# A change to a kernel

A Trainium2 kernel in raw Bass. Each change is traced through the code before it is run; then its result is given, and at the end why.

## The inputs

From the reference program:

~~~python
D_MODEL = 1024
BATCH = 1
SEQ = 256
DEPTH = 2
DEC_BATCH = 8
DEC_SEQ = 4
PAST_LEN = 2048
PAGE_SIZE = 128
SSD_HEAD_DIM = 64
SSD_INNER = D_MODEL
SSD_HEADS = SSD_INNER // SSD_HEAD_DIM
SSD_GROUPS = 2
SSD_HPG = SSD_HEADS // SSD_GROUPS
SSD_STATE = 128
SSD_CONV = 4
SSD_CHUNK = 128
SSD_CONV_DIM = SSD_INNER + 2 * SSD_GROUPS * SSD_STATE
SSD_IN = SSD_INNER + SSD_CONV_DIM + SSD_HEADS
RWKV_HEAD_DIM = 64
RWKV_DIM = D_MODEL
RWKV_HEADS = RWKV_DIM // RWKV_HEAD_DIM
RWKV_DECAY_LORA = 64
RWKV_A_LORA = 64
RWKV_GATE_LORA = 128
RWKV_IN = 3 * RWKV_DIM + RWKV_DECAY_LORA + RWKV_A_LORA + RWKV_GATE_LORA
RWKV_LN_EPS = 64e-5
MLA_HEADS = 8
MLA_NOPE = 128
MLA_ROPE = 64
MLA_QK = MLA_NOPE + MLA_ROPE
MLA_V = 128
MLA_Q_RANK = 512
MLA_KV_RANK = 256
MLA_IN = MLA_Q_RANK + MLA_KV_RANK + MLA_ROPE
MLA_OUT = MLA_HEADS * MLA_V
ROPE_BASE = 10000.0
Q_BLOCK = 128
IN_DIM = SSD_IN + RWKV_IN + MLA_IN
N_BRANCH = 3
D_FF = 2816
FFN_CONV = 3
NORM_EPS = 1e-6
~~~

The reference program's inputs, by name, type and shape:

~~~text
x_prompt: float32 [1, 256, 1024]
x_sample: float32 [8, 4, 1024]
cache_kv_latent: float32 [2, 160, 128, 256]
cache_k_rope: float32 [2, 160, 128, 64]
page_table: int32 [8, 16]
state_ssm: float32 [2, 8, 16, 64, 128]
state_ssm_conv: float32 [2, 8, 3, 1536]
state_rwkv: float32 [2, 8, 16, 64, 64]
state_rwkv_shift: float32 [2, 8, 3328]
state_ffn_conv: float32 [2, 8, 2, 5632]
norm_mix_g: float32 [2, 1024]
w_in: float32 [2, 1024, 6736]
ssd_conv_w: float32 [2, 4, 1536]
ssd_conv_b: float32 [2, 1536]
ssd_dt_bias: float32 [2, 16]
ssd_a_log: float32 [2, 16]
ssd_d: float32 [2, 16]
ssd_norm_g: float32 [2, 1024]
rwkv_shift_mu: float32 [2, 3328]
rwkv_w0: float32 [2, 1024]
rwkv_w_up: float32 [2, 64, 1024]
rwkv_a0: float32 [2, 1024]
rwkv_a_up: float32 [2, 64, 1024]
rwkv_g_up: float32 [2, 128, 1024]
rwkv_k_k: float32 [2, 1024]
rwkv_k_a: float32 [2, 1024]
rwkv_r_k: float32 [2, 16, 64]
rwkv_ln_g: float32 [2, 1024]
rwkv_ln_b: float32 [2, 1024]
mla_q_a_g: float32 [2, 512]
mla_w_q_b: float32 [2, 512, 8, 192]
mla_kv_a_g: float32 [2, 256]
mla_w_kb: float32 [2, 256, 8, 128]
mla_w_vb: float32 [2, 256, 8, 128]
mla_q_norm_g: float32 [2, 192]
mla_k_norm_g: float32 [2, 192]
w_gate: float32 [2, 1024, 3072]
b_gate: float32 [2, 3072]
w_o_ssd: float32 [2, 1024, 1024]
w_o_rwkv: float32 [2, 1024, 1024]
w_o_mla: float32 [2, 1024, 1024]
w_out: float32 [2, 1024, 1024]
norm_ffn_g: float32 [2, 1024]
ffn_w_up: float32 [2, 1024, 5632]
ffn_conv_w: float32 [2, 3, 5632]
ffn_conv_b: float32 [2, 5632]
ffn_w_down: float32 [2, 2816, 1024]
~~~

## The kernel

This version passes the check below. Parts that the changes do not touch are left out, as marked.

~~~python
from contextlib import ExitStack
import numpy as np
import concourse.bass as bass
from concourse import mybir
F32 = mybir.dt.float32
I32 = mybir.dt.int32
F32R = mybir.dt.float32r
ALU = mybir.AluOpType
ACT = mybir.ActivationFunctionType
AX = mybir.AxisListType
ds = bass.ds
P = 128
# ... lines 13 to 16 left out
NB = 8
# ... lines 18 to 20 left out
TOK = [(0, 128), (128, 128), (SEQ, NSAM)]
PAGES = 16
# ... lines 23 to 29 left out
HEADS, NOPE, ROPE, QRANK, KVRANK = 8, 128, 64, 512, 256
# ... lines 31 to 38 left out
CH = 64
RING = 3
BANK = 512
# ... lines 42 to 69 left out
        at, n = CCOL[name]
# ... lines 71 to 93 left out
    inv = np.float32(10000.0) ** (-np.arange(32, dtype=np.float32) / np.float32(32))
# ... lines 95 to 120 left out
    def __init__(self, eng, sem, base=0):
        self.eng, self.sem, self.base, self.n = eng, sem, base, 0
# ... lines 123 to 129 left out
    def col(self, name, j=0, n=None, rows=P):
        at, width = CCOL[name]
        return self.const[0:rows, at + j:at + (width if n is None else j + n)]
    def par(self, name, j=0, n=1):
        at, width = PCOL[name]
# ... lines 135 to 139 left out
        sp = " ".join(names)
        first = f"(l {names[0]})" if names else "l"
        return s.rearrange(f"l {sp} -> {first} {' '.join(names[1:])}")
class Stage:
# ... lines 144 to 152 left out
    def sem(self, name):
        s = self.nc.alloc_semaphore(name + self.tag)
        self.sems.append(s)
        return s
    def sb(self, name, shape, dt=F32):
        return self.ctx.enter_context(self.nc.sbuf_tensor(name + self.tag, shape, dt))
    def ps(self, name, shape, dt=F32):
        return self.ctx.enter_context(self.nc.psum_tensor(name + self.tag, shape, dt))
    def adopt(self, sems):
        self.sems += sems
# ... lines 163 to 210 left out
    at = (turn * RING + slot) * width + first_col
    sp.dma_start(ring[:, slot, :].rearrange("p (t n) -> p t n", n=width),
                 w[:, ds(at, width)].rearrange("(t p) n -> p t n", p=P)).then_inc(loaded[slot], 16)
def round_unit(nc, act, ring, heads, loaded, multiplied, rounded, turn, slot, first, per=16, tiles=DT * 2):
# ... lines 215 to 218 left out
def rest_unit(ops, eng, ring, heads, rests, rounded, split, turn, slot, tiles=DT * 2):
# ... lines 220 to 223 left out
    nc.tensor.matmul(out, wh, xh, start=start, stop=False)
    nc.tensor.matmul(out, wh, xl, start=False, stop=False)
    return nc.tensor.matmul(out, wl, xh, start=False, stop=stop)
# ... lines 227 to 241 left out
def mla_project(nc, k):
    w = k.ldram("w_in")
    with Stage(nc) as st:
        ring, ring0 = st.sb("mla_w", [P, 3, DT, 256]), st.sb("mla_w_first_rest", [P, 6, 256])
        heads, rests = st.sb("mla_w_heads", [P, 2, DT, 256], F32R), st.sb("mla_w_rests", [P, 2, DT, 256], F32R)
        sq = st.sb("mla_sq", [P, 6, T])
        inv = ring0[:, :, :].rearrange("p t n -> p (t n)")[:, 0:2 * T].rearrange("p (n t) -> p n t", n=2)
# ... lines 249 to 267 left out
        made, kept, squared = st.sem("products_made"), st.sem("products_kept"), st.sem("squared")
        summed, inverse, scaled = st.sem("summed"), st.sem("inverse_root"), st.sem("scaled")
        turned, lat_kept, step = st.sem("transposed"), st.sem("latent_rows_ready"), st.sem("dve_step")
        rotated, back, back_kept, stored = st.sem("rotated"), st.sem("kpe_turned_back"), st.sem("kpe_T_ready"), k.latents_stored
        gathered = st.sem("pages_gathered")
        with st.block() as block:
# ... lines 274 to 337 left out
                    last = nc.tensor.transpose(banks[0:rows, 2, n * ROPE:(n + 1) * ROPE], kpeT[:, first:first + rows], k.col("ident", 0, ROPE, ROPE))
# ... lines 339 to 347 left out
                    last = nc.tensor.transpose(banks[0:ROPE, 5, first:first + rows], k.kpe_tm[0:rows, n, :], k.col("ident", 0, rows, rows))
# ... lines 349 to 392 left out
            def _(dve):
# ... lines 394 to 401 left out
                def rwkv_rows(n):
                    cols = slice(n * P, (n + 1) * P)
# ... lines 404 to 449 left out
def mla_qkv(nc, k):
    with Stage(nc) as st:
# ... lines 452 to 456 left out
        ss = st.sb("qk_sumsq", [P, 2, 2, HEADS])
        sq = k.sq
# ... lines 459 to 464 left out
        turned, t_kept = st.sem("bank_turned"), st.sem("bank_kept")
        st.adopt([k.latents_stored])
        Q_BANKS = ((4, 5, 6), (0, 1, 2), (3, 4, 5))
        GROUPS = [(what, part, half) for what in ("q", "k") for half in range(2) for part in range(2)]
# ... lines 469 to 511 left out
                nc.tensor.transpose(banks[:, 7, 0:32], gain[0:32, 0:NOPE], k.col("ident", 0, 32, 32))
                nc.tensor.transpose(banks[0:ROPE, 7, 32:64], gain[0:32, NOPE:QK], k.col("ident", 0, 32, 32)).then_inc(gain_turned, 1)
# ... lines 514 to 605 left out
def mla_prompt(nc, k):
    with Stage(nc) as st:
        s = st.sb("scores", [P, 2, 384])
        pT = st.sb("probs_T", [P, 2, 384])
        top, den = st.sb("score_max", [P, 2, 2]), st.sb("prob_sum", [P, 2, 2])
# ... lines 611 to 618 left out
        scored, masked, peaked, exped = (st.sem(n) for n in ("scored", "masked", "max_ready", "exp_ready"))
        normed, turned, t_kept, out, o_kept, step = (st.sem(n) for n in ("probs_normed", "probs_turned", "probs_T_ready", "head_made", "head_kept", "dve_step"))
        spans = ((0, 128), (128, 384))
        with st.block() as block:
# ... lines 623 to 635 left out
            def _(pe):
                def score(h):
                    b = h % 2
                    if h >= 2:
                        pe.wait_ge(masked, h - 1)
                    for qt, (a, z) in enumerate(spans):
                        o = banks[:, b, a:z]
                        qs = slice(qt * P, (qt + 1) * P)
                        nc.tensor.matmul(o, k.qnT[:, h, qs], k.knT[:, h, 0:z - a], start=True, stop=False, skip_group_check=True)
                        last = nc.tensor.matmul(o, k.qrT[:, h, qs], k.krT[:, h, 0:z - a], start=False, stop=True, skip_group_check=True)
                    last.then_inc(scored, 1)
# ... lines 647 to 652 left out
                        last = nc.tensor.transpose(banks[:, 2 + b, j * P:(j + 1) * P], s[:, b, j * P:(j + 1) * P], k.col("ident"))
# ... lines 654 to 680 left out
            def _(act):
# ... lines 682 to 687 left out
                def keep_turned(h):
# ... lines 689 to 691 left out
                    nc.scalar.copy(pT[:, h % 2, :], banks[:, 2 + h % 2, 0:384]).then_inc(t_kept, 1)
# ... lines 693 to 695 left out
                nc.scalar.activation(k.sam_sq, k.sam_q, ACT.Square).then_inc(sam_squared, 1)
# ... lines 697 to 714 left out
            def _(dve):
                c = Chain(dve, step)
                causal = k.col("causal", 0, P)
                def peaks(h):
                    b = h % 2
                    dve.wait_ge(scored, h + 1)
# ... lines 721 to 729 left out
                    nc.vector.tensor_scalar(top[:, b, :], top[:, b, :], -1.0, None, ALU.mult).then_inc(peaked, 1)
# ... lines 731 to 740 left out
                nc.vector.tensor_reduce(sam_ss[:, :], k.sam_sq, AX.X, ALU.add).then_inc(sam_summed, 1)
                for h in range(HEADS + 1):
# ... lines 743 to 746 left out
                    if h == 2:
                        dve.wait_ge(sam_inverse, 2)
# ... lines 749 to 755 stand in the diff
    for q in range(4):
        sp.dma_start(k.blk[32 * q:32 * q + 32, i, :, :, :, :].rearrange("i j t r f -> i (j t r) f"), latents[q]).then_inc(k.in_b[i], 16)
def load_rope_blocks(sp, k, b, half):
    ropes = k.d["page_ropes"][b][:, 4 * half:4 * half + 4, :, :, :].rearrange("i j t x (h f) -> x h i (j t) f", f=32)
    for q in range(4):
        sp.dma_start(k.rblk[32 * q:32 * q + 32, half, :, :, :].rearrange("i j t f -> i (j t) f"), ropes[q // 2, q % 2]).then_inc(k.in_rb[half], 16)
# ... lines 762 to 765 left out
def mla_absorb(nc, k):
    with Stage(nc) as st:
        kbT = st.sb("w_kb_T", [P, HEADS, KVRANK])
        sq = st.sb("new_key_sq", [NSAM, HEADS * NOPE])
        sqp = st.sb("new_rope_sq", [NSAM, ROPE])
        ss, ssp = st.sb("new_key_sumsq", [NSAM, HEADS]), st.sb("new_rope_sumsq", [NSAM, 1])
        mask = st.sb("new_mask", [NSAM, NSAM])
        banks = st.ps("absorb_banks", [P, 8, BANK])
# ... lines 774 to 780 stand in the diff
                load_blocks(sp, k, 0)
                load_rope_blocks(sp, k, 0, 0)
# ... lines 783 to 786 left out
            def _(pe):
# ... lines 788 to 798 left out
                pe.wait_ge(t_kept, 4)
# ... lines 800 to 804 left out
                pe.wait_ge(qa_kept, 3)
                for r in range(2):
                    nc.tensor.matmul(banks[0:NSAM, 7, 0:256], k.ckvT[:, r, SEQ:T], k.qa[:, r, :, :].rearrange("p b c -> p (b c)"),
                                     start=r == 0, stop=False)
                nc.tensor.matmul(banks[0:NSAM, 7, 0:256], k.kpe_rT[:, SEQ:T], k.qr[0:ROPE, 0, :, :].rearrange("p b c -> p (b c)"),
                                 start=False, stop=True).then_inc(new_made, 1)
            @block.scalar
            def _(act):
                for r in range(2):
                    for half in range(2):
# ... lines 815 to 827 stand in the diff
                nc.scalar.activation(ss[:, :], ss[:, :], ACT.Exp, scale=-0.5).then_inc(inverse, 1)
            @block.vector
            def _(dve):
                c = Chain(dve, step)
                nc.vector.memset(k.new_c[NSAM:2 * NSAM, :], 0.0)
                nc.vector.memset(k.new_c[2 * NSAM:P, :], 0.0)
# ... lines 834 to 840 stand in the diff
                                          banks[:, 4, r * 256:(r + 1) * 256].rearrange("p (h b t) -> p h b t", h=HEADS, b=NB)).then_inc(qa_kept, 1)
                for half in range(2):
                    rows = slice(ROPE * half, ROPE * half + ROPE)
                    last = nc.vector.tensor_copy(k.qr[rows, half, :, :].rearrange("p b (h t) -> p h b t", h=HEADS),
                                                 k.qrT[:, :, SEQ:T].rearrange("p h (b t) -> p h b t", b=NB))
                last.then_inc(qa_kept, 1)
                nc.vector.memset(k.qr[ROPE:P, 0, :, :], 0.0)
                nc.vector.memset(k.qr[0:ROPE, 1, :, :], 0.0)
# ... lines 849 to 857 stand in the diff
                c(nc.vector.tensor_tensor(out, banks[0:NSAM, 7, 0:256].rearrange("p (b h t) -> p b h t", b=NB, h=HEADS),
                                          bc(ss[:, :], NS).unsqueeze(1).to_broadcast([NSAM, NB, HEADS, NS]), ALU.mult))
                c(nc.vector.tensor_tensor(out, out, mask[:, :].rearrange("p (b t) -> p b t", b=NB).unsqueeze(2).to_broadcast([NSAM, NB, HEADS, NS]), ALU.add))
def rwkv_sample_pool(nc, k, pool, step):
# ... lines 862 to 873 left out
    for v0 in range(0, 64, VQ):
        rows = slice(v0, v0 + VQ)
        S, tmp = k.state[:, rows, :], k.state_tmp[:, :, :]
        for t in range(NS):
# ... lines 878 to 880 left out
            c(nc.gpsimd.tensor_tensor(S, S, tmp, ALU.subtract))
# ... lines 882 to 885 left out
VQ = 16
POOL_STEPS = 64 // VQ * NS * (2 * 7 + 5)
# ... lines 888 to 897 stand in the diff
    GROUPS = len(VALUES)
# ... lines 899 to 907 stand in the diff
        free = k.w_kb[:, :, :].rearrange("p a b -> p (a b)")
        def reuse(first, *shape):
            n = int(np.prod(shape))
            letters = "abc"[:len(shape)]
            spaced = " ".join(letters)
# ... lines 913 to 938 stand in the diff
        outed, sums_kept, folded, divided, step, ready = (st.sem(n) for n in (
            "latent_sums_made", "latent_sums_kept", "groups_folded", "latent_out_ready", "dve_step", "constants_ready"))
        new_kept, peak_ready = st.sem("new_scores_kept"), st.sem("query_max_ready")
# ... lines 942 to 973 stand in the diff
                        n = 4 * b + BLK + g
# ... lines 975 to 979 left out
                        if b + 1 < NB:
# ... lines 981 to 994 stand in the diff
                    sp.dma_start(k.ldram("s_rwkv")[b:b + 1].rearrange("b h v k -> (b h) (v k)"),
# ... lines 996 to 998 left out
            def _(pool):
                pool.wait_ge(rows_back, 16 * (1 + NB))
# ... lines 1001 to 1031 stand in the diff
                        nc.tensor.transpose(mbank[0:32, 0:128], top[:, :], k.col("ident")).then_inc(top_turned, 1)
                    if at == SPREAD:
                        pe.wait_ge(peaked, b + 1)
                        nc.tensor.matmul(mbank[:, 288:320], k.const[0:32, CCOL["ones"][0]:CCOL["ones"][0] + P], diag[:, :],
                                         start=True, stop=True, skip_group_check=True).then_inc(spread, 1)
                    if at in VALUES:
# ... lines 1038 to 1047 stand in the diff
                    if at == FOLD:
                        pe.wait_ge(sums_kept, b + 1)
                        for r in range(2):
                            nc.tensor.matmul(mbank[:, 320 + r * 32:320 + (r + 1) * 32], sums[:, r * P:(r + 1) * P], fold[:, :],
                                             start=True, stop=True, skip_group_check=True)
                        nc.tensor.matmul(mbank[:, 384:416], sums[:, KVRANK:LW].to_broadcast([P, P]), fold[:, :],
                                         start=True, stop=True, skip_group_check=True).then_inc(folded, 1)
# ... lines 1055 to 1084 stand in the diff
                            if not (is_first(b) and half == 0):
                                act.wait_ge(rope_sum, b * 2 + half)
                            nc.scalar.activation(kpe_sq[:, :, :], kpe[:, 8 * half:8 * half + 8, :], ACT.Square).then_inc(rope_sq, 1)
# ... lines 1088 to 1093 stand in the diff
                    if at == EXP:
                        act.wait_ge(inverse, b * 2 + 1)
                        nc.scalar.activation(ss[:, slot, :, :], ss[:, slot, :, :], ACT.Exp, scale=-0.5).then_inc(inverse, 1)
                    if at == NEW:
                        nc.scalar.copy(s[:, slot, PAGES, :], k.new_scores[:, ds(b, 1), :].rearrange("p o c -> p (o c)")).then_inc(new_kept, 1)
                    if at == TURN_TOP:
                        act.wait_ge(peak_ready, b + 1)
                        nc.scalar.activation(diag[:, :], k.col("ident", 0, 32, 32), ACT.Copy, scale=peak[:, 0:1]).then_inc(peaked, 1)
# ... lines 1102 to 1152 stand in the diff
                            nc.vector.tensor_reduce(ssp[:, 8 * half:8 * half + 8], kpe_sq[:, :, :], AX.X, ALU.add).then_inc(rope_sum, 1)
                        if not is_first(b):
                            finish(b - 1, 1 - slot, j)
                def finish(b, slot, at):
                    if at == TOTAL:
                        dve.wait_ge(summed, b * PAGES + PAGES)
                        dve.wait_ge(rope_sum, b * 2 + 2)
# ... lines 1160 to 1166 stand in the diff
                        dve.wait_ge(scaled, b + 1)
                        dve.wait_ge(new_kept, b + 1)
                        nc.vector.tensor_reduce(top[:, :], s[:, slot, :, :].rearrange("p j c -> p c j"), AX.X, ALU.max).then_inc(topped, 1)
                    if at == TURN_TOP:
                        dve.wait_ge(top_turned, b + 1)
                        nc.vector.tensor_reduce(peak[:, :], mbank[0:32, 0:128], AX.X, ALU.max).then_inc(peak_ready, 1)
                    if at == SPREAD:
                        dve.wait_ge(spread, b + 1)
# ... lines 1175 to 1181 stand in the diff
                        dve.wait_ge(step, b + 1)
# ... lines 1183 to 1193 stand in the diff
                seqs(dve, body, finish)
def ssd_project(nc, k):
# ... lines 1196 to 1202 left out
        heads, rests = st.sb("w_heads", [P, RING, DT * G * P], F32R), st.sb("w_rests", [P, RING, DT * G * P], F32R)
# ... lines 1204 to 1222 left out
        turned, rows_kept, stored, dt_made = (st.sem(n) for n in ("rows_turned", "rows_kept", "rows_stored", "dt_made"))
# ... lines 1224 to 1274 left out
                            last = nc.tensor.transpose(banks[:, 7, t * NSAM:(t + 1) * NSAM], sam_rows[:, t * P:(t + 1) * P], k.col("ident", 0, NSAM, NSAM))
# ... lines 1276 to 1279 left out
                    last = nc.tensor.transpose(banks[0:27, 2 + t // 4, t % 4 * P:(t % 4 + 1) * P], last_T[:, t, :], k.col("ident"))
# ... lines 1281 to 1390 left out
def merge(nc, k):
    N = 3 * DT
    NU = N + DT // 2
    wg = k.ldram("w_gate")
    with Stage(nc) as st:
        ring = st.sb("w_ring", [P, RING, 2 * DT * P])
        heads, rests = st.sb("w_heads", [P, RING, 2 * DT * P], F32R), st.sb("w_rests", [P, RING, 2 * DT * P], F32R)
# ... lines 1398 to 1405 left out
        sq, inv = merged, gate
        squared, summed, inverse, y_ready = (st.sem(n) for n in ("squared", "squares_summed", "inverse_root", "ssd_normed"))
        HALF = DT * P // 2
# ... lines 1409 to 1415 left out
        with st.block() as block:
# ... lines 1417 to 1509 left out
            def _(dve):
# ... lines 1511 to 1530 left out
                for u in range(N):
# ... lines 1532 to 1540 left out
                    ps = banks[:, 2 * (u % 4) + 1, 0:T]
# ... lines 1542 to 1554 left out
def ffn(nc, k):
# ... lines 1556 to 1558 left out
    with Stage(nc) as st:
        ring = st.sb("w_ring", [P, RING, 2 * DT * P])
        heads, rests = st.sb("w_heads", [P, RING, 2 * DT * P], F32R), st.sb("w_rests", [P, RING, 2 * DT * P], F32R)
        raw = st.sb("up_padded", [P, RING, 2, W])
        work = st.sb("squares_then_conv", [P, RING * 3 * W])
        sq = work[:, 0:DT * T].rearrange("p (d t) -> p d t", d=DT)
# ... lines 1565 to 1574 left out
        step, kept, turned, rows_kept = (st.sem(n) for n in ("dve_step", "pads_zero", "rows_turned", "rows_kept"))
        stored = [st.sem(f"rows_stored{r}") for r in range(3)]
        added = st.sem("x_added")
        squared, summed, inverse, scaled, headed, rested = (st.sem(n) for n in (
            "squared", "squares_summed", "inverse_root_ready", "norm_scaled", "norm_headed", "norm_rested"))
        total, inv = banks[:, 7, 0:T], prod[:, 0, :]
# ... lines 1581 to 1638 left out
                            last = nc.tensor.transpose(banks[0:18, q % 6, i * P:(i + 1) * P], last_T[:, 4 * q + i, :], k.col("ident"))
# ... lines 1640 to 1769 left out
        turned, kept, stored = st.sem("x_turned"), st.sem("x_rows_ready"), st.sem("x_stored")
# ... lines 1771 to 1775 left out
                        last = nc.tensor.transpose(banks[0:rows, 2 * n + d // 4, d % 4 * P:(d % 4 + 1) * P], k.xT[:, d, first:first + rows], k.col("ident"))
# ... lines 1777 to 1794 left out
        last = nc.tensor.matmul(total, k.col("ones"), sq[:, d, :], start=d == 0, stop=d == DT - 1, skip_group_check=True)
# ... lines 1796 to 1798 left out
    nc.scalar.activation(inv, total, ACT.Ln, bias=k.col("eps"), scale=1.0 / D).then_inc(inverse, 1)
    act.wait_ge(inverse, 1)
    nc.scalar.activation(inv, inv, ACT.Exp, scale=-0.5).then_inc(inverse, 1)
# ... lines 1802 to 1813 left out
def rwkv_enter(nc, k):
    UNITS = [24, 25] + list(range(8, 16)) + list(range(0, 8)) + list(range(16, 24))
    N = len(UNITS)
# ... lines 1817 to 1829 left out
    RK = {13: 0, 15: 1, 20: 2, 23: 3}
# ... lines 1831 to 1834 left out
    LAST = {12: (8, 4), 13: (12, 4), 15: (0, 4), 19: (4, 4), 20: (24, 2), 23: (16, 4), N: (20, 4)}
    with Stage(nc) as st:
        ring = st.sb("w_ring", [P, RING, DT * P])
        heads, rests = st.sb("w_heads", [P, RING, DT * P], F32R), st.sb("w_rests", [P, RING, DT * P], F32R)
# ... lines 1839 to 1844 left out
        inv = squares[:, 1, :]
        last_T = st.sb("last_u", [P, RT, 1 + NB])
        keep_mu, keep_ka = st.sb("one_minus_mu", [P, RT]), st.sb("one_minus_k_a", [P, DT])
        sq = k.o_rwkv
# ... lines 1849 to 1860 left out
        p_turned, p_copied, s_turned, s_copied, kept_ready, lo_zero = (st.sem(n) for n in (
            "param_rows_turned", "params_copied", "state_rows_turned", "states_copied", "complements_ready", "lora_pads_zero"))
        squared, summed, inverse, scaled, headed, rested = (st.sem(n) for n in (
            "squared", "squares_summed", "inverse_root_ready", "norm_scaled", "norm_headed", "norm_rested"))
        turned, rows_out, stored = st.sem("last_transposed"), st.sem("last_rows_ready"), st.sem("last_stored")
# ... lines 1866 to 1869 left out
        cum_ready, before, to_end, e_before, e_end, samples_kept = (st.sem(n) for n in (
            "decay_sums_ready", "sum_before_ready", "sum_to_end_ready", "exp_before", "exp_to_end", "kk_samples_kept"))
# ... lines 1872 to 1894 left out
        def two(buf, p, cols=slice(None)):
# ... lines 1896 to 1980 left out
                        last = nc.tensor.transpose(banks[0:1 + NB, 2 + done % 2, i * P:(i + 1) * P], last_T[:, first + i, :], k.col("ident"))
# ... lines 1982 to 1985 left out
                nc.tensor.transpose(banks[:, 7, 0:n], rows[0:n, 0, :], k.col("ident", 0, n, n)).then_inc(p_turned, 1)
# ... lines 1987 to 1992 left out
                            last = nc.tensor.transpose(turn_shift[:, t * NB:(t + 1) * NB], shift_rows[:, t * P:(t + 1) * P], k.col("ident", 0, NB, NB))
# ... lines 1994 to 2004 left out
                            last = nc.tensor.transpose(banks[:, 2, t * P:t * P + n], rows[0:n, t, :], k.col("ident", 0, n, n))
# ... lines 2006 to 2262 left out
def rwkv_tiles(nc, k):
    CHUNKS = SEQ // CH
# ... lines 2265 to 2267 left out
        L, Ln, X, Y, Z, BR, KR, v_tm = (st.sb(n, [P, CHUNKS, BANK]) for n in ("L", "L_level", "X", "Y", "Z", "BR", "KR", "v_tm"))
# ... lines 2269 to 2273 left out
        H, S = flat(k.bendT[:, :, :]), flat(k.kendT[:, :, :])
# ... lines 2275 to 2339 left out
                        last = nc.tensor.transpose(banks[:, 2 * slot + t // 4, t % 4 * P:(t % 4 + 1) * P], block(t), k.col("ident"))
# ... lines 2341 to 2560 left out
def ssd_tiles(nc, k):
    SAM = 2
    cols = [slice(first, first + rows) for first, rows in TOK]
    with Stage(nc) as st:
# ... lines 2565 to 2598 left out
        with st.block() as block:
            @block.tensor
            def _(pe):
                ident = k.col("ident")
# ... lines 2603 to 2936 left out
def layer_program(nc, k):
    def sb_in(scope, side="left"):
        return lambda name, shape: scope.enter_context(nc.sbuf_tensor(name, shape, F32, side=side))
    with ExitStack() as lay:
# ... lines 2941 to 2947 left out
        gates, cache = ExitStack(), ExitStack()
        with rw:
# ... lines 2950 to 2957 left out
            k.first_in, k.state_stored = nc.alloc_semaphore("first_mla_weights_loaded"), nc.alloc_semaphore("prompt_state_stored")
# ... lines 2959 to 2964 left out
        with ExitStack() as ml:
# ... lines 2966 to 2971 left out
            with ExitStack() as m1:
                sb = sb_in(m1)
                k.qnT, k.qrT = sb("qnT", [P, HEADS, T]), sb("qrT", [ROPE, HEADS, T])
                with ExitStack() as m2:
                    sb = sb_in(m2)
                    k.cqT = sb("cqT", [P, 4, T])
                    k.latents_stored = nc.alloc_semaphore("latents_stored")
# ... lines 2979 to 2983 left out
                    k.v_tm = sb("v_prompt_tm", [P, 2, HEADS * NOPE])
                    mla_qkv(nc, k)
                    k.vec_y = sb_in(lay, "right")("vec_y", [P, NS, 64])
                    sb = sb_in(cache, "right")
                    k.vec, k.vec_sa = sb("vec", [P, 6, NS, 64]), sb("vec_sa", [P, 64])
                    k.state, k.state_tmp = sb("rwkv_state", [P, 64, 64]), sb("rwkv_state_tmp", [P, VQ, 64])
                    k.rows_back = nc.alloc_semaphore("rwkv_rows_back")
# ... lines 2991 to 3001 stand in the diff
        with ExitStack() as sd:
# ... lines 3003 to 3008 left out
def hybrid_trunk(nc, dram):
# ... lines 3010 to 3014 left out
    with ExitStack() as ctx:
        def sb(name, shape, dt=F32):
            return ctx.enter_context(nc.sbuf_tensor(name, shape, dt))
# ... lines 3018 to 3068 left out
~~~

## The check

Each version is built for the chip and then run in the instruction-level simulator with its race detector on. The run must end, and the outputs must be finite and agree with the reference within bounds. A version can fail by a data race, a semaphore race, a deadlock, NaN or inf, wrong values, a read of memory that it has not written, or a refusal by the build. The simulator fills memory that was never written with NaN and refuses most reads of bytes that still belong to an earlier tile.

## Change 1, to the kernel above

~~~diff
--- before.py
+++ after.py
@@ -749,7 +749,6 @@
                         nc.vector.tensor_tensor(k.sam_q, k.sam_q, bc(sam_ss[:, :], QK), ALU.mult).then_inc(sam_normed, 1)
 BLK = 3
 KW = HEADS * NOPE
-WQ = KW + 64
 def load_blocks(sp, k, n):
     b, g, i = n // 4, n % 4, n % BLK
     latents = k.d["page_latents"][b][:, 4 * g:4 * g + 4, :].rearrange("i j (m q f) -> q i (j m) f", q=4, f=32)
@@ -774,7 +773,6 @@
         turned, t_kept, made, qa_kept = st.sem("kb_turned"), st.sem("kb_T_kept"), st.sem("qa_made"), st.sem("qa_kept")
         new_made, squared, summed, inverse, step = (st.sem(n) for n in ("new_keys_made", "new_squared", "new_summed", "new_inverse", "dve_step"))
         w_heads = st.sem("weight_heads_ready")
-        FIRST_QUERIES = (slice(0, 32), slice(32 + KW, WQ))
         with st.block() as block:
             @block.sync
             def _(sp):
@@ -815,13 +813,10 @@
                         act.wait_ge(turned, 2 * r + half + 1)
                         nc.scalar.copy(kbT[:, 4 * half:4 * half + 4, r * P:(r + 1) * P],
                                        banks[:, 2 * r + half, :].rearrange("p (i n) -> p i n", n=P)).then_inc(t_kept, 1)
-                nc.scalar.copy(k.wh[:, :, 32:32 + KW], k.w_kb[:, :, :]).then_inc(w_heads, 1)
+                nc.scalar.copy(k.wh[:, :, :], k.w_kb[:, :, :]).then_inc(w_heads, 1)
                 act.wait_ge(new_made, 1)
                 nc.scalar.activation(sq[:, :], banks[0:NSAM, 5:7, :], ACT.Square).then_inc(squared, 1)
                 nc.scalar.activation(sqp[:, :], k.kpe_tm[0:NSAM, 2, :], ACT.Square, accum_out=ssp[:, :]).then_inc(squared, 1)
-                act.wait_ge(qa_kept, 2)
-                for b, cols in enumerate(FIRST_QUERIES):
-                    nc.scalar.copy(k.wh[:, :, cols], k.qa[:, :, b, :]).then_inc(k.q_headed, 1)
                 act.wait_ge(summed, 1)
                 nc.scalar.activation(ss[:, :], ss[:, :], ACT.Ln, bias=k.col("eps", rows=NSAM), scale=1.0 / QK).then_inc(inverse, 1)
                 act.wait_ge(inverse, 1)
@@ -834,7 +829,7 @@
                 nc.vector.memset(k.new_scores[:, :, :], -1e30)
                 c(nc.vector.tensor_scalar(mask[:, :], k.col("segtri", rows=NSAM), -1.0, 1e30, ALU.add, ALU.mult))
                 dve.wait_ge(w_heads, 1)
-                nc.vector.tensor_tensor(k.wl[:, :, 32:32 + KW], k.w_kb[:, :, :], k.wh[:, :, 32:32 + KW].bitcast(F32), ALU.subtract)
+                nc.vector.tensor_tensor(k.wl[:, :, :], k.w_kb[:, :, :], k.wh[:, :, :].bitcast(F32), ALU.subtract)
                 dve.wait_ge(made, 1)
                 for r in range(2):
                     nc.vector.tensor_copy(k.qa[:, r, :, :].rearrange("p b (h t) -> p h b t", h=HEADS),
@@ -849,9 +844,6 @@
                 dve.wait_ge(squared, 2)
                 c(nc.vector.tensor_reduce(ss[:, :], sq[:, :].rearrange("p (h e) -> p h e", e=NOPE), AX.X, ALU.add))
                 nc.vector.tensor_scalar(ss[:, :], ss[:, :], ssp[:, 0:1], None, ALU.add).then_inc(summed, 1)
-                for b, cols in enumerate(FIRST_QUERIES):
-                    dve.wait_ge(k.q_headed, b + 1)
-                    nc.vector.tensor_tensor(k.wl[:, :, cols], k.qa[:, :, b, :], k.wh[:, :, cols].bitcast(F32), ALU.subtract).then_inc(k.q_split, 1)
                 dve.wait_ge(inverse, 2)
                 dve.wait_ge(new_made, 2)
                 out = k.new_scores[0:NSAM, :, :].rearrange("p b (h t) -> p b h t", h=HEADS)
@@ -888,10 +880,12 @@
 def cache_attention(nc, k):
     J = PAGES + 1
     LAST = NB - 1
-    KB = (KW + 32) // 3
+    HALF = KW // 2
     LW = KVRANK + 1
+    QUAD = 4
+    QUADS = PAGES // QUAD
+    RC, RK = 2 * QUAD, QUAD
     ROPE_AT = (10, 13)
-    Q_AT = 8
     NEW = 0
     TOTAL, LN, EXP, SCALE, TOP, TURN_TOP, SPREAD, SOFT = 0, 1, 2, 3, 4, 6, 7, 8
     VALUES = {10: (0, 8), 12: (8, J)}
@@ -899,9 +893,11 @@
     AHEAD = 3
     KEEP, FOLD, DIVIDE = 13, 14, 15
     with Stage(nc) as st:
-        lat = st.sb("latents", [P, 2, PAGES, LW])
+        lat = st.sb("latents", [P, PAGES, LW])
         kpe, blk, rblk, wh, wl = k.kpe, k.blk, k.rblk, k.wh, k.wl
+        cT = st.sb("latent_T", [P, RC, KVRANK])
         ch, cl = st.sb("latent_T_head", [P, 2, KVRANK], F32R), st.sb("latent_T_rest", [P, 2, KVRANK], F32R)
+        sS = st.sb("query_scores", [P, 2, P])
         new_c1 = st.sb("new_c_and_one", [P, LW])
         sums = st.sb("latent_sums", [P, LW])
         fold = st.sb("fold_groups", [P, 32])
@@ -913,26 +909,26 @@
             return free[:, first:first + n].rearrange(f"p ({spaced}) -> p {spaced}", **dict(zip(letters, shape)))
         s = reuse(0, 2, J, 32)
         ss = reuse(1088, 2, PAGES, HEADS)
-        kpT = reuse(1344, 2, P)
-        top, inv, diag = (reuse(1600 + 32 * n, 1, 32)[:, 0, :] for n in range(3))
+        kpT = reuse(1344, RK, P)
+        top, inv, diag = (reuse(1856 + 32 * n, 1, 32)[:, 0, :] for n in range(3))
         diag = diag[0:32, :]
         kpe_sq = k.samT[:, 0:2, :, :].rearrange("p a b c -> p (a b c)").rearrange("p (j c) -> p j c", c=ROPE)
-        sq = st.sb("key_sq", [P, 2, KW + 32])
+        sq = st.sb("key_sq", [P, 2, KW])
         ssp = st.sb("rope_sumsq", [P, PAGES])
         peak = st.sb("query_max", [32, 1])
         acc = k.qa
-        kbank = st.ps("key_banks", [P, 6, BANK])
-        xbank = st.ps("turn_bank", [P, 2 * P])
+        kbank = st.ps("key_banks", [P, 4, BANK])
+        sbank = st.ps("score_bank", [P, BANK])
         mbank = st.ps("misc_bank", [P, BANK])
-        in_l = [st.sem(f"latents_loaded{i}") for i in range(2)]
+        in_l = st.sem("latents_loaded")
         in_r, in_b, in_rb, rows_back = k.in_r, k.in_b, k.in_rb, k.rows_back
         st.adopt([in_r, *in_b, *in_rb, rows_back])
         LATE = {b: [n for n in GATHER["cache"] if n // PAGES == b] for b in range(NB)}
         gathered = {b: st.sem(f"pages_gathered{b}") for b in LATE if LATE[b]}
-        q_headed, q_split = k.q_headed, k.q_split
-        st.adopt([q_headed, q_split])
-        turned, headed, t_kept, keyed, scored, squared, summed, taken = (st.sem(n) for n in (
-            "page_turned", "page_head_ready", "page_T_ready", "page_keys_made", "page_scored", "page_squared", "page_summed", "page_scores_kept"))
+        turned, headed, t_kept, keyed, squared, summed = (st.sem(n) for n in (
+            "page_turned", "page_head_ready", "page_rest_ready", "page_keys_made", "page_squared", "page_summed"))
+        scored, s_kept, s_turned, taken = (st.sem(n) for n in (
+            "quad_scored", "quad_scores_kept", "quad_scores_turned", "quad_scores_taken"))
         rope_sq, rope_sum, tot, inverse = (st.sem(n) for n in ("rope_squared", "rope_summed", "sumsq_total", "inverse_root"))
         scaled, topped, top_turned, peaked, spread, shifted, exped = (st.sem(n) for n in (
             "scores_scaled", "page_max_ready", "max_turned", "max_diag_ready", "max_spread", "scores_shifted", "exp_ready"))
@@ -942,32 +938,31 @@
         pool_step, rwkv_out = st.sem("pool_step"), st.sem("rwkv_rows_stored")
         def seqs(eng, body, finish):
             for b in range(NB):
-                body(b, b % 2, b // 2)
+                body(b, b % 2)
             for at in range(TOTAL, DIVIDE + 1):
                 finish(LAST, 1, at)
         def is_first(b):
-            return isinstance(b, int) and b == 0
+            return b == 0
         def is_last(b):
-            return isinstance(b, int) and b == LAST
-        def query_cols(slot):
-            return slice(0, 32) if slot == 0 else slice(32 + KW, WQ)
-        def first_key(slot):
-            return 32 if slot == 0 else 0
-        def score_place(x, slot):
-            return (3 * x, 0) if slot == 0 else (3 * x + 2, KB - 32)
+            return b == LAST
+        def scores_of(quad):
+            return sbank[:, quad % 2 * P:(quad % 2 + 1) * P]
+        def turned_scores_of(quad):
+            return sbank[:, (2 + quad % 2) * P:(3 + quad % 2) * P]
+        def quad_to_turn(b, j):
+            return b * QUADS + j // QUAD - 1 if j % QUAD == 1 and (b or j > QUAD) else None
         with st.block() as block:
             @block.sync
             def _(sp):
                 def load_latents(b):
-                    if b >= 2:
-                        sp.wait_ge(outed, (b - 2) * GROUPS + GROUPS)
+                    if b:
+                        sp.wait_ge(outed, b * GROUPS)
                     for t in range(4):
-                        sp.dma_start(lat[32 * t:32 * t + 32, b % 2, :, 0:KVRANK],
-                                     k.d["page_latents"][b][:, :, t * KVRANK:(t + 1) * KVRANK]).then_inc(in_l[b % 2], 16)
+                        sp.dma_start(lat[32 * t:32 * t + 32, :, 0:KVRANK],
+                                     k.d["page_latents"][b][:, :, t * KVRANK:(t + 1) * KVRANK]).then_inc(in_l, 16)
                 load_blocks(sp, k, 2)
                 load_rope_blocks(sp, k, 0, 1)
                 load_ropes(sp, k, 0)
-                load_latents(0)
                 late = list(GATHER["cache"])
                 for b in range(NB):
                     for g in range(4):
@@ -981,14 +976,14 @@
                             if g % 2:
                                 sp.wait_ge(turned, PAGES * b + 8 * (g // 2) + 8)
                                 load_rope_blocks(sp, k, b + 1, g // 2)
-                            if g == 3:
-                                load_latents(b + 1)
                         for page in late[:2]:
                             gather_pages(sp, k, [page], gathered[page // PAGES])
                         late = late[2:]
                         if b + 1 < NB and g == 3:
                             sp.wait_ge(rope_sq, b * 2 + 2)
                             load_ropes(sp, k, b + 1)
+                        if g == 3:
+                            load_latents(b)
                 assert not late
                 sp.wait_ge(pool_step, POOL_STEPS)
                 for b in range(NB):
@@ -1001,31 +996,50 @@
                 assert rwkv_sample_pool(nc, k, pool, pool_step) == POOL_STEPS
             @block.tensor
             def _(pe):
-                def body(b, slot, uses):
+                def score(b, quad):
+                    if quad >= 2:
+                        pe.wait_ge(s_kept, quad - 1)
+                    for r in range(2):
+                        for g in range(QUAD):
+                            n = quad * QUAD + g
+                            nc.tensor.matmul(scores_of(quad)[32 * g:32 * g + 32, :], k.qa[:, r, b, :], cT[:, n % RC, r * P:(r + 1) * P],
+                                             start=r == 0, stop=False, skip_group_check=True)
+                    for g in range(QUAD):
+                        n = quad * QUAD + g
+                        last = nc.tensor.matmul(scores_of(quad)[32 * g:32 * g + 32, :], k.qr[:, n % 2, b, :], kpT[:, n // 2 % RK, :],
+                                                start=False, stop=True, skip_group_check=True)
+                    last.then_inc(scored, 1)
+                def turn_scores(quad):
+                    pe.wait_ge(s_kept, quad + 1)
+                    if quad >= 2:
+                        pe.wait_ge(taken, quad - 1)
+                    nc.tensor.transpose(turned_scores_of(quad), sS[:, quad % 2, :], k.col("ident")).then_inc(s_turned, 1)
+                def body(b, slot):
                     base = b * PAGES
-                    pe.wait_ge(q_split, b + 1)
                     for j in range(PAGES):
                         x = j % 2
                         pe.wait_ge(t_kept, base + (j + 1))
                         if not (is_first(b) and j < 2):
-                            pe.wait_ge(taken, base + (j - 1))
-                        at = 32 if slot else 0
-                        for n in range(3):
-                            cols = slice(at + n * KB, at + (n + 1) * KB)
+                            pe.wait_ge(squared, base + (j - 1))
+                        for n in range(2):
+                            cols = slice(n * HALF, (n + 1) * HALF)
                             for r in range(2):
                                 for m, (c, w) in enumerate(((ch, wh), (ch, wl), (cl, wh))):
-                                    last = nc.tensor.matmul(kbank[:, 3 * x + n, 0:KB], c[:, x, r * P:(r + 1) * P], w[:, r, cols],
+                                    last = nc.tensor.matmul(kbank[:, 2 * x + n, :], c[:, x, r * P:(r + 1) * P], w[:, r, cols],
                                                             start=r == 0 and m == 0, stop=r == 1 and m == 2, skip_group_check=True)
                         last.then_inc(keyed, 1)
-                        bank, o = score_place(x, slot)
-                        nc.tensor.matmul(kbank[:, bank, o:o + 32], kpT[:, j // 2 % 2, :], k.qr[:, x, ds(b, 1), :].rearrange("p o c -> p (o c)"),
-                                         start=False, stop=True, skip_group_check=True).then_inc(scored, 1)
+                        if quad_to_turn(b, j) is not None:
+                            turn_scores(quad_to_turn(b, j))
+                        if j % QUAD == QUAD - 1:
+                            score(b, (base + j) // QUAD)
                         if not is_first(b):
                             finish(b - 1, 1 - slot, j)
                 def finish(b, slot, at):
+                    if at == TOTAL and is_last(b):
+                        turn_scores(NB * QUADS - 1)
                     if at == TURN_TOP:
                         if is_last(b):
-                            pe.wait_ge(taken, NB * PAGES - 1)
+                            pe.wait_ge(squared, NB * PAGES - 1)
                             for _ in range(6):
                                 nc.tensor.matmul(kbank[:, 0, :], k.col("ident"), k.const[:, 0:BANK], start=True, stop=True, skip_group_check=True)
                         pe.wait_ge(topped, b + 1)
@@ -1038,10 +1052,10 @@
                         if at == min(VALUES):
                             pe.wait_ge(ready, 4)
                             pe.wait_ge(exped, b + 1)
-                            pe.wait_ge(in_l[slot], b // 2 * 64 + 64)
+                            pe.wait_ge(in_l, b * 64 + 64)
                         for j in range(*VALUES[at]):
                             g = j % 4
-                            c = lat[:, slot, j, :] if j < PAGES else new_c1[:, :]
+                            c = lat[:, j, :] if j < PAGES else new_c1[:, :]
                             last = nc.tensor.matmul(mbank[32 * g:32 * g + 32, 0:LW], s[:, slot, j, :], c, start=j < 4, stop=j + 4 >= J,
                                                     skip_group_check=True)
                         last.then_inc(outed, 1)
@@ -1055,30 +1069,34 @@
                 seqs(pe, body, finish)
             @block.scalar
             def _(act):
-                def query(b, slot):
-                    nc.scalar.copy(wh[:, :, query_cols(slot)], k.qa[:, :, ds(b, 1), :].rearrange("p r o c -> p r (o c)")).then_inc(q_headed, 1)
-                def head(b, j):
-                    x = j % 2
-                    act.wait_ge(turned, b * PAGES + (j + 1))
-                    if not (is_first(b) and j < 2):
-                        act.wait_ge(scored, b * PAGES + (j - 1))
-                    nc.scalar.copy(ch[:, x, :], xbank[:, :]).then_inc(headed, 1)
-                def body(b, slot, uses):
+                def head(n):
+                    act.wait_ge(turned, n + 1)
+                    if n >= 2:
+                        act.wait_ge(keyed, n - 1)
+                    nc.scalar.copy(ch[:, n % 2, :], cT[:, n % RC, :]).then_inc(headed, 1)
+                def keep_scores(quad):
+                    act.wait_ge(scored, quad + 1)
+                    if quad >= 2:
+                        act.wait_ge(s_turned, quad - 1)
+                    nc.scalar.copy(sS[:, quad % 2, :], scores_of(quad)).then_inc(s_kept, 1)
+                def take_scores(quad):
+                    b, q = quad // QUADS, quad % QUADS
+                    act.wait_ge(s_turned, quad + 1)
+                    nc.scalar.copy(s[:, b % 2, QUAD * q:QUAD * q + QUAD, :].rearrange("p j c -> p (j c)"), turned_scores_of(quad)).then_inc(taken, 1)
+                def body(b, slot):
                     base = b * PAGES
                     for j in range(PAGES):
                         x = j % 2
-                        if j + 2 < PAGES:
-                            head(b, j + 2)
-                        elif not is_last(b):
-                            head(b + 1, j + 2 - PAGES)
-                        act.wait_ge(scored, base + (j + 1))
+                        if base + j + 2 < NB * PAGES:
+                            head(base + j + 2)
+                        act.wait_ge(keyed, base + (j + 1))
                         if not (is_first(b) and j < 2):
                             act.wait_ge(summed, base + (j - 1))
-                        nc.scalar.activation(sq[:, x, :], kbank[:, 3 * x:3 * x + 3, 0:KB], ACT.Square).then_inc(squared, 1)
-                        bank, o = score_place(x, slot)
-                        nc.scalar.copy(s[:, slot, j, :], kbank[:, bank, o:o + 32]).then_inc(taken, 1)
-                        if j == Q_AT and not is_first(b) and not is_last(b):
-                            query(b + 1, 1 - slot)
+                        nc.scalar.activation(sq[:, x, :], kbank[:, 2 * x:2 * x + 2, :].rearrange("p a n -> p (a n)"), ACT.Square).then_inc(squared, 1)
+                        if quad_to_turn(b, j) is not None:
+                            take_scores(quad_to_turn(b, j))
+                        if j % QUAD == QUAD - 1:
+                            keep_scores((base + j) // QUAD)
                         if j in ROPE_AT:
                             half = ROPE_AT.index(j)
                             act.wait_ge(in_r, b * 64 + 64)
@@ -1088,6 +1106,8 @@
                         if not is_first(b):
                             finish(b - 1, 1 - slot, j)
                 def finish(b, slot, at):
+                    if at == TOTAL and is_last(b):
+                        take_scores(NB * QUADS - 1)
                     if at == LN:
                         act.wait_ge(tot, b + 1)
                         nc.scalar.activation(ss[:, slot, :, :], ss[:, slot, :, :], ACT.Ln, bias=k.col("eps"), scale=1.0 / QK).then_inc(inverse, 1)
@@ -1102,51 +1122,38 @@
                     if at == SOFT:
                         act.wait_ge(shifted, b + 1)
                         nc.scalar.activation(s[:, slot, :, :], s[:, slot, :, :], ACT.Exp).then_inc(exped, 1)
-                head(0, 0)
-                head(0, 1)
+                head(0)
+                head(1)
                 seqs(act, body, finish)
             @block.vector
             def _(dve):
-                def query_rest(b, slot):
-                    dve.wait_ge(q_headed, b + 1)
-                    cols = query_cols(slot)
-                    nc.vector.tensor_tensor(wl[:, :, cols], k.qa[:, :, ds(b, 1), :].rearrange("p r o c -> p r (o c)"),
-                                            wh[:, :, cols].bitcast(F32), ALU.subtract).then_inc(q_split, 1)
                 def turn(n):
                     x, group, at = n % 2, n // 4, n % 4
                     i = group % BLK
                     if at == 0:
                         dve.wait_ge(in_b[i], (group // BLK + 1) * 64)
+                    if n >= RC:
+                        dve.wait_ge(scored, (n - RC) // QUAD + 1)
                     if x == 0:
                         half = n // 8 % 2
                         if n % 8 == 0:
                             dve.wait_ge(in_rb[half], n // PAGES * 64 + 64)
-                        if n >= 4:
-                            dve.wait_ge(scored, n - 2)
-                        nc.vector.transpose(kpT[:, n // 2 % 2, :], rblk[:, half, n % 8 // 2, :, :].rearrange("p t f -> p (t f)"))
-                    if n:
-                        dve.wait_ge(t_kept, n)
-                    nc.vector.transpose(xbank[:, :].rearrange("p (r t i) -> p r t i", r=2, t=4),
+                        nc.vector.transpose(kpT[:, n // 2 % RK, :], rblk[:, half, n % 8 // 2, :, :].rearrange("p t f -> p (t f)"))
+                    nc.vector.transpose(cT[:, n % RC, :].rearrange("p (r t i) -> p r t i", r=2, t=4),
                                         blk[:, i, at, :, :, :].rearrange("p t r f -> p r t f")).then_inc(turned, 1)
-                def rest(b, j):
-                    x = j % 2
-                    dve.wait_ge(headed, b * PAGES + (j + 1))
-                    nc.vector.tensor_tensor(cl[:, x, :], xbank[:, :], ch[:, x, :].bitcast(F32), ALU.subtract).then_inc(t_kept, 1)
-                def body(b, slot, uses):
+                def rest(n):
+                    dve.wait_ge(headed, n + 1)
+                    nc.vector.tensor_tensor(cl[:, n % 2, :], cT[:, n % RC, :], ch[:, n % 2, :].bitcast(F32), ALU.subtract).then_inc(t_kept, 1)
+                def body(b, slot):
                     base = b * PAGES
                     for j in range(PAGES):
                         x = j % 2
-                        if j + 2 < PAGES:
-                            rest(b, j + 2)
-                        elif not is_last(b):
-                            rest(b + 1, j + 2 - PAGES)
+                        if base + j + 2 < NB * PAGES:
+                            rest(base + j + 2)
                         if base + j + AHEAD < NB * PAGES:
                             turn(base + j + AHEAD)
                         dve.wait_ge(squared, base + (j + 1))
-                        f = first_key(slot)
-                        nc.vector.tensor_reduce(ss[:, slot, j, :], sq[:, x, f:f + KW].rearrange("p (h e) -> p h e", e=NOPE), AX.X, ALU.add).then_inc(summed, 1)
-                        if j == Q_AT and not is_first(b) and not is_last(b):
-                            query_rest(b + 1, 1 - slot)
+                        nc.vector.tensor_reduce(ss[:, slot, j, :], sq[:, x, :].rearrange("p (h e) -> p h e", e=NOPE), AX.X, ALU.add).then_inc(summed, 1)
                         if j - 1 in ROPE_AT:
                             half = ROPE_AT.index(j - 1)
                             dve.wait_ge(rope_sq, b * 2 + (half + 1))
@@ -1160,7 +1167,7 @@
                         nc.vector.tensor_tensor(ss[:, slot, :, :], ss[:, slot, :, :], bc(ssp[:, :], HEADS), ALU.add).then_inc(tot, 1)
                     if at == SCALE:
                         dve.wait_ge(inverse, b * 2 + 2)
-                        dve.wait_ge(taken, b * PAGES + PAGES)
+                        dve.wait_ge(taken, b * QUADS + QUADS)
                         sv = s[:, slot, 0:PAGES, :].rearrange("p j (h t) -> p (j h) t", t=NS)
                         nc.vector.tensor_tensor(sv, sv, bc(ss[:, slot, :, :].rearrange("p j h -> p (j h)"), NS), ALU.mult).then_inc(scaled, 1)
                     if at == TOP:
@@ -1175,7 +1182,7 @@
                         nc.vector.tensor_tensor(s[:, slot, :, :], s[:, slot, :, :], mbank[:, 288:320].unsqueeze(1).to_broadcast([P, J, 32]), ALU.subtract).then_inc(shifted, 1)
                     if at == KEEP:
                         dve.wait_ge(outed, b * GROUPS + GROUPS)
-                        nc.vector.tensor_copy(sums[:, :], mbank[:, 0:LW]).then_inc(sums_kept, 1)
+                        nc.vector.tensor_copy(sums[:, 0:LW], mbank[:, 0:LW]).then_inc(sums_kept, 1)
                     if at == DIVIDE:
                         dve.wait_ge(folded, b + 1)
                         nc.vector.reciprocal(inv[:, :], mbank[:, 384:416]).then_inc(step, 1)
@@ -1183,11 +1190,11 @@
                         nc.vector.tensor_tensor(acc[:, :, ds(b, 1), :].rearrange("p r o c -> p r (o c)"), mbank[:, 320:384].rearrange("p (r c) -> p r c", r=2),
                                                 inv[:, :].unsqueeze(1).to_broadcast([P, 2, 32]), ALU.mult).then_inc(divided, 1)
                 turn(0)
-                rest(0, 0)
+                rest(0)
                 turn(1)
-                rest(0, 1)
+                rest(1)
                 turn(2)
-                nc.vector.memset(lat[:, :, :, KVRANK:LW], 1.0).then_inc(ready, 1)
+                nc.vector.memset(lat[:, :, KVRANK:LW], 1.0).then_inc(ready, 1)
                 nc.vector.memset(new_c1[:, KVRANK:LW], 1.0).then_inc(ready, 1)
                 nc.vector.tensor_copy(new_c1[:, 0:KVRANK], k.new_c[:, :]).then_inc(ready, 1)
                 nc.vector.tensor_reduce(fold[:, :], k.col("ident").rearrange("p (g c) -> p c g", g=4), AX.X, ALU.add).then_inc(ready, 1)
@@ -2991,11 +2998,10 @@
                     mla_prompt(nc, k)
                 k.blk, k.rblk = sb("latent_blocks", [P, BLK, 4, 4, 2, 32]), sb("rope_blocks", [P, 2, 4, 4, 32])
                 k.kpe = sb("rope_keys", [P, PAGES, ROPE])
-                k.wh, k.wl = (cache.enter_context(nc.sbuf_tensor(n, [P, 2, WQ], F32R, side="right")) for n in ("w_kb_head", "w_kb_rest"))
+                k.wh, k.wl = (cache.enter_context(nc.sbuf_tensor(n, [P, 2, KW], F32R, side="right")) for n in ("w_kb_head", "w_kb_rest"))
                 k.in_b = [nc.alloc_semaphore(f"blocks_loaded{i}") for i in range(BLK)]
                 k.in_rb = [nc.alloc_semaphore(f"rope_blocks_loaded{h}") for h in range(2)]
                 k.in_r = nc.alloc_semaphore("rope_keys_loaded")
-                k.q_headed, k.q_split = nc.alloc_semaphore("query_heads_ready"), nc.alloc_semaphore("query_split")
                 mla_absorb(nc, k)
             cache_attention(nc, k)
         cache.close()
~~~

### Trace

1. The diff, in order.
- `WQ` and `FIRST_QUERIES` go. `k.wh` and `k.wl` shrink to `[P, 2, KW]`, and `q_headed` and `q_split` are removed with their producers and waits.
- `lat` becomes one slot with one semaphore `in_l`. New SBUF: `cT` (8 pages) and `sS` (2 slots). `kpT` grows to 4 slots and `sq` narrows.
- PSUM: `kbank` has 4 banks, `xbank` goes, and `sbank` is one bank of 512 columns.
- Semaphores `s_kept` and `s_turned` are new. `scored` and `taken` now count quads of four pages.
- SP issues `load_latents(b)` at g == 3 of sample b.
- PE gains `score` and `turn_scores`. ACT gains `keep_scores` and `take_scores`. DVE turns pages into `cT`.

2. Space and the reused region. `lat` loses 16448 bytes per partition, `cT` adds 8192, `sS` adds 1024, and `sq` and the weights shrink. SBUF use falls. In `free`, `s` takes 2·17·32 = 1088 columns, `ss` takes 256 to reach 1344, `kpT` takes 512 to reach 1856, and three 32-column pieces reach 1952 of 2048. PSUM use is 4 + 1 + 1 = 6 banks. This closes.

3. Absorb. ACT copies all of `w_kb` to `wh` and increments `w_heads`; DVE waits for it, then writes `wl`. The removed ACT `wait_ge(qa_kept, 2)` guarded only the removed query copies, and PE still waits for `qa_kept` 3. Every column of `wh` and `wl` that the key matmuls read is written.

4. Values of a quad. For g = 0..3, the output is partitions 32g..32g+31 and 128 columns: `qa[:, r, b, :]` is stationary `[128, 32]` and `cT` is moving `[128, 128]`. `start` holds at r = 0 only, then r = 1 and the rope matmul accumulate. The four groups lie in different quadrants, and no other start falls between the three writes of one quadrant. `qr[:, n % 2]` has its other half zeroed, so it selects the right page of the pair in `kpT`. The transpose yields tokens by (g c), which matches `s[:, b % 2, 4q:4q+4, :]`. Values hold, and all of `sS` is written.

5. `cT` and `kpT` reuse. `turn(8)` at DVE j = 5 writes slot 0 and waits for `scored` 1, which PE gives at j = 3. That needs `t_kept` 4, made by `rest(3)` at DVE j = 1. `turn(12)` at j = 9 waits for `scored` 2 from PE j = 7, needing `rest(7)` at DVE j = 5. Middle trips repeat this. `kpT` slot n//2 % 4 spans eight pages and has the same guard. The earlier ACT read of a `cT` slot is covered by `headed`.

6. `ch`, `cl`, `kbank`. `head(n)` waits for `keyed` n-1, so page n-2 has been multiplied. `rest(n)` follows `headed` n+1. PE page j waits for `squared` base+j-1, hence the square of page j-2, before reusing banks 2x and 2x+1. The last warm-up matmuls write bank 0 after `squared` 127, which covers page 126. Closed.

7. Could the quad pipeline deadlock? Quad 0: PE scores at j = 3 and ACT keeps at j = 3. PE turns at j = 5 after `s_kept` 1, and ACT takes at j = 5 after `s_turned` 1. Quad 2 is scored at j = 11 after `s_kept` 1 and turned at j = 13 after `taken` 1. Quad 3 is turned and taken at j = 1 of the next sample, and DVE's SCALE at j = 3 waits for `taken` 4. Quad 31 is turned and taken at TOTAL. No cycle appears.

8. `lat`. SP loads sample b after `outed` 2b, which PE reaches at j = 12 of body b. PE values of sample b wait for `in_l` 64b+64 in body b+1 at j = 10. The next load follows `outed` 2b+2, later than that wait, so increments of two loads never mix. The ones column lies outside the DMA columns.

9. `sbank` as a bank. Scores sit in columns 0..255 and turned scores in 256..511, all partitions, in one 2 KiB bank. The Trainium skill (PSUM page) states that two engines in one bank and quadrant collide even at disjoint columns, and says to guard by bank and quadrant. So is each PE write ordered against each ACT read?
- `keep_scores(0)` against `turn_scores(0)`: PE waits for `s_kept` 1. Ordered.
- `take_scores(0)` reads columns 256..383 at ACT j = 5. PE's next write to the bank is `score(0, 1)` at j = 7, columns 128..255.

10. Which waits stand before `score(0, 1)`? Quad 1 has no `s_kept` wait because `if quad >= 2` is false. PE j = 7 waits for `t_kept` 8 and `squared` 6.
- `squared` 6 is the square of page 5, issued on ACT before `take_scores(0)` in the same trip.
- `t_kept` 8 comes from `rest(7)`, which waits for `headed` 8, from `head(7)` at the top of ACT's j = 5 trip. It too precedes the take.
- `taken` is first awaited by PE at quad 2's turn, j = 13.
- For b = 0 no `finish` runs.
Nothing orders the ACT read before the PE write.

11. The pattern recurs. Quad 2 is scored at j = 11 and waits for `s_kept` 1 and `squared` 10, while `take_scores(1)` follows the tenth square at ACT j = 9. Quad 3 of a sample is taken at j = 1 of the next, and PE's score at j = 3 waits only for `squared` base+2, before that take. Columns are disjoint, so no byte is corrupted by overlap; the conflict is only of the bank.

12. How likely is overlap in time? Twelve 512-column matmuls stand between PE's wait at j = 7 and its first score matmul. The take is one 128-column copy placed directly behind the square. On a normal schedule the copy ends first. A detector that goes by ordering would report the pair; one that asks for simultaneous access, or compares bytes only, would not.

13. Weighing. Values, slots, space, counts and progress close. The one open fault is `take_scores(quad - 1)` on ACT against `score(b, quad)` on PE in `sbank`, met first at sample 0, j = 7. It is missing order on every schedule, though probably not simultaneous. The forecast is a data race through a PSUM bank conflict, with real uncertainty as to the detector's rule.

Verdict before the run: it fails with a data race (chance of passing: 45 in 100).

### Result

The version failed with a data race.

~~~text
PsumBankConflict: PSUM bank conflict (core 0): PE WRITE(score_bank_8) and the earlier Activation READ(score_bank_8) both use PSUM bank 4, partitions 0-31, and nothing orders them: the earlier instruction is Activation instruction #359 and engine PE is only synchronized with Activation instructions through #358.
Prior Instruction I-12093 : ACT TensorCopy wait:S[quad_scores_turned_8]>=1 out=[dt.float32@w_kb_set:[[2048, 128], [1, 128]]] in=[dt.float32@score_bank_8_set+256:[[512, 128], [1, 128]]]  update:S[quad_scores_taken_8]++1
Current Instruction I-9645 :  PE Matmult out=[dt.float32@score_bank_8_set+128:[[512, 32], [1, 128]]] in=[dt.float32@latent_T_8_set+1024:[[2048, 128], [1, 128]], dt.float32@qa_set:[[512, 128], [1, 32]]] start_tensor_calc=True stop_tensor_calc=False tile_size=(128, 32) tile_position=(0, 0) 
~~~

## Trying a fix

Step 10 found this fault. Activation #359 is `take_scores(0)` reading from column 256, #358 the square of page 5. The PE write at `score_bank_8`+128, with `latent_T_8`+1024 as page 4, is `score(0, 1)`. Step 11's later quads need the same order, so the wait belongs in `score`.

~~~diff
--- before.py
+++ after.py
@@ -998,6 +998,6 @@
             def _(pe):
                 def score(b, quad):
-                    if quad >= 2:
-                        pe.wait_ge(s_kept, quad - 1)
+                    if quad:
+                        pe.wait_ge(taken, quad)
                     for r in range(2):
                         for g in range(QUAD):
~~~

`taken` reaches `quad` when `take_scores(quad - 1)` ends, and the keep of that quad precedes it, so the replaced wait is implied. Turns still wait for their keep. Each awaited take stands two trips before the score, including across samples, and depends only on earlier PE work, so no cycle arises. Space is unchanged. The remaining risk is a fault in another buffer that this message hid. Chance of passing: 88 in 100.

The patched version passed the check.

The run confirms that ordering each score behind the previous take satisfies the check; the patched version was not run on a chip. The patch cures the fault and gives up the overlap of `score(b, quad)` with `take_scores(quad - 1)`. Turned scores in one of the two spare banks, with a stricter `taken` wait in `turn_scores`, is another place. "depends only on earlier PE work" is false: ACT's trip also waits for DVE's `summed`.

## Why change 1 failed

The deciding rule, that disjoint columns of one bank and quadrant still conflict between two engines, stands in the message and on the Trainium skill's PSUM page. Before the change, `pe.wait_ge(taken, base + (j - 1))` held PE back before it rewrote a bank that ACT's score copy had read.

On a chip, accesses that coincide would raise the error and spoil the read. Twelve key matmuls precede the write, so coincidence is unlikely but not excluded (not run).

The trace in hindsight. The forecast was right, and steps 9 and 10 decided it.

Step 11 has two false phrases. "waits only for `squared` base+2": PE at j = 3 of a later sample also waits for `t_kept` base+4 and `s_kept` quad-1, though neither covers the take. "no byte is corrupted by overlap": the Trainium skill reports wrong data measured in colliding reads at disjoint columns.

Step 12's doubt about the detector is settled: it reports by missing order. Its timing estimate rests on no run.

To carry over. When two buffers are packed into one PSUM bank, as scores and their transposes are here, check every pair of accesses by two engines for an ordering wait by bank and quadrant, even at disjoint columns, including the first trips where an `if quad >= 2` guard is skipped.
